# A change to a kernel

A Trainium2 kernel in Tile. Each change is traced through the code before it is run; then its result is given, and at the end why.

## The inputs

From the reference program:

~~~python
D_MODEL = 2048
BATCH = 1
SEQ = 128
DEPTH = 2
DEC_BATCH = 1
DEC_SEQ = 128
PAST_LEN = 128
GRID_W = 64
H_RET = 8
DK_RET = 128
DV_RET = 128
D_RET = H_RET * DV_RET
H_ATT = 8
H_KV = 2
G_ATT = H_ATT // H_KV
DH_ATT = 128
D_ATT = H_ATT * DH_ATT
D_MIX = D_RET + D_ATT
D_IN = 2 * H_RET * DK_RET + 2 * H_RET * DV_RET + H_ATT * DH_ATT + 2 * H_KV * DH_ATT
WINDOW = 128
BLOCK = 128
D_FF = 5632
CONV_W = 3
N_MOD = 6
ROPE_BASE = 10000.0
EPS = 1e-6
NEG_INF = -1e30
kernel_name = "hybrid_retention_swa_prefix_dit_step"
_drawn_inputs = setup_inputs
def setup_inputs(seed: int = 0) -> dict:
    key = jax.random.key(seed)
    ks = jax.random.split(key, 20)
    f32 = jnp.float32
    nrm = lambda k, shape, s: jax.random.normal(k, shape, f32) * s
    base_decay = jnp.log1p(-(2.0 ** (-5.0 - jnp.arange(H_RET, dtype=f32))))
    return {
        "x_prompt": nrm(ks[0], (BATCH, SEQ, D_MODEL), 1.0),
        "x_sample": nrm(ks[1], (DEC_BATCH, DEC_SEQ, D_MODEL), 1.0),
        "cache_k": nrm(ks[2], (DEC_BATCH, DEPTH, H_KV, PAST_LEN, DH_ATT), 1.0),
        "cache_v": nrm(ks[3], (DEC_BATCH, DEPTH, H_KV, PAST_LEN, DH_ATT), 1.0),
        "state_ret": nrm(ks[4], (DEC_BATCH, DEPTH, 2, H_RET, DK_RET, DV_RET), 0.1),
        "c": nrm(ks[5], (DEC_BATCH, D_MODEL), 1.0),
        "c_ctx": nrm(ks[6], (D_MODEL,), 1.0),
        "w_mod": nrm(ks[7], (DEPTH, D_MODEL, N_MOD * D_MODEL), 0.5 * D_MODEL ** -0.5),
        "b_mod": nrm(ks[8], (DEPTH, N_MOD * D_MODEL), 0.02),
        "w_in": nrm(ks[9], (DEPTH, D_MODEL, D_IN), D_MODEL ** -0.5),
        "w_out": nrm(ks[10], (DEPTH, D_MIX, D_MODEL), D_MIX ** -0.5),
        "ret_log_decay": base_decay * (1.0 + nrm(ks[11], (DEPTH, 2, H_RET), 0.05)),
        "ret_gn": 1.0 + nrm(ks[12], (DEPTH, D_RET), 0.02),
        "att_sink": nrm(ks[13], (DEPTH, H_ATT), 0.5),
        "w_up": nrm(ks[14], (DEPTH, D_MODEL, 2 * D_FF), D_MODEL ** -0.5),
        "conv_w": nrm(ks[15], (DEPTH, CONV_W, 2 * D_FF), CONV_W ** -0.5),
        "conv_b": nrm(ks[16], (DEPTH, 2 * D_FF), 0.02),
        "w_down": nrm(ks[17], (DEPTH, D_FF, D_MODEL), D_FF ** -0.5),
        "final_gain": 1.0 + nrm(ks[18], (D_MODEL,), 0.02),
    }
def setup_inputs(seed=0):
    import zlib
    import numpy as np
    out = dict(_drawn_inputs(seed))
    spreads = {}
    factors = {'cache_k': 2.903,
     'state_ret': 2.98,
     'ret_gn': 8.0,
     'att_sink': 8.0,
     'conv_b': 7.386,
     'final_gain': 2.843}
    for name, (base, spread) in spreads.items():
        noise = np.random.default_rng([zlib.crc32(name.encode()), seed]).standard_normal(out[name].shape)
        drawn = base * np.exp(spread * noise) if base else spread * noise
        out[name] = __import__('jax').numpy.asarray(drawn.astype(out[name].dtype))
    for name, factor in factors.items():
        out[name] = (out[name] * factor).astype(out[name].dtype)
    return out
~~~

## The kernel

This version passes the check below.

~~~python
from collections import deque
from contextlib import ExitStack
import concourse.bass as bass
import concourse.tile as tile
from concourse import mybir
from concourse._compat import with_exitstack
F32 = mybir.dt.float32
F32R = mybir.dt.float32r
BF16 = mybir.dt.bfloat16
AF = mybir.ActivationFunctionType
ALU = mybir.AluOpType
AX = mybir.AxisListType
P = 128
D = 2048
KC = D // P
DEPTH = 2
NH = 8
FF = 5632
FC = FF // P
EPS = 1e-6
SCALE = 128 ** -0.5
PIECE = 8
UNIT = 8
MUNIT = 16
LOOK = 3
RAWB = 5
MODB = 3
THIRDS = ((0, 16), (16, 16), (32, 12))
_C = {}
_n = 0
for _name, _w in (("ident", 128), ("bmod", DEPTH * 96), ("perm", 128), ("cos", 128), ("sin", 128), ("diff", 128),
                  ("idx", 4), ("convw", DEPTH * 3 * 2 * FC),
                  ("convb", DEPTH * 2 * FC), ("gn", DEPTH * NH), ("gain", KC), ("sink", DEPTH * NH),
                  ("lgd", DEPTH * 2 * NH)):
    _C[_name] = (_n, _w)
    _n += _w
NCST = _n
WIDE = 8
WNAME = {"kv": "w_in", "q": "w_in", "ret": "w_in", "out": "w_out", "up": "w_up", "down": "w_down"}
def build_work():
    groups, items = [], []
    def add(kind, l, ns, kcs, **kw):
        groups.append(dict(kind=kind, l=l, ns=ns, kcs=kcs, key=f"{WNAME[kind]}{l}", parts=1, **kw))
        return len(groups) - 1
    def item(gi, kcs, part=0, major=0):
        order = [(i, kc) for kc in kcs[:major] for i in range(4)]
        order += [(i, kc) for i in range(4) for kc in kcs[major:]]
        items.append(dict(g=gi, order=order, part=part))
    def duo(ga, gb):
        order = [(i, kc) for kc in full[:12] for i in range(8)]
        order += [(i + k, kc) for i in range(0, 8, 2) for k in range(2) for kc in full[12:]]
        items.append(dict(g=ga, gb=gb, order=order, part=0))
    full = list(range(KC))
    mix = list(range(8, 16)) + list(range(8))
    for l in range(DEPTH):
        heads = [add("kv", l, [40, 41, 42, 43], full)]
        heads += [add("q", l, [32 + 4 * g + i for i in range(4)], full, g=g) for g in range(2)]
        heads += [add("ret", l, [h, 8 + h, 16 + h, 24 + h], full, h=h) for h in range(NH)]
        if l == 0:
            for q in range(3):
                for gi in heads[:WIDE]:
                    groups[gi]["parts"] = 4
                    item(gi, full[4 * q:4 * q + 4], q)
            for i in (0, 1, 2, 8, 3, 4, 9, 5, 6, 7, 10):
                item(heads[i], full[12:] if i < WIDE else full, 3 if i < WIDE else 0)
        else:
            duo(heads[0], heads[1])
            for gi in heads[2:]:
                item(gi, full)
        for j in range(4):
            item(add("out", l, [4 * j + i for i in range(4)], mix), mix, major=12 if j == 0 else 0)
        for t, (c0, nc_) in enumerate(THIRDS):
            for c in range(c0, c0 + nc_, 2):
                gi = add("up", l, [c, FC + c, c + 1, FC + c + 1], full, c=c, c0=c0)
                if c == 2:
                    duo(gi - 1, gi)
                elif c > 2:
                    item(gi, full)
            kcs = list(range(nc_))
            for j in range(4):
                gi = add("down", l, [4 * j + i for i in range(4)], kcs, c0=c0, last=t == len(THIRDS) - 1)
                item(gi, kcs, major=nc_ - 4 if j == 0 else 0)
    pieces, units, length = [], [], {}
    for it in items:
        g = groups[it["g"]]
        key = g["key"]
        for a in range(0, len(it["order"]), PIECE):
            if not units or units[-1]["key"] != key or units[-1]["n"] == UNIT:
                if units:
                    pieces[-1]["lastp"] = True
                units.append(dict(key=key, n=0, off=length.get(key, 0), tiles=[]))
            u = units[-1]
            tiles = it["order"][a:a + PIECE]
            pieces.append(dict(u=len(units) - 1, a=u["n"], it=it, first=a == 0, tiles=tiles, lastp=False))
            base = g.get("c0", 0) if g["kind"] == "down" else 0
            ns = g["ns"] + (groups[it["gb"]]["ns"] if "gb" in it else [])
            u["tiles"] += [(base + kc, ns[n]) for n, kc in tiles]
            u["n"] += PIECE
            length[key] = length.get(key, 0) + PIECE
    pieces[-1]["lastp"] = True
    return groups, items, pieces, units, length
MU = KC * KC // MUNIT
PESEQ = [(0, 2), (0, 3)]
QSTART = [(0, 1 - i // 2, b) for b in range(4) for i in (0, 2)]
QMID = [(1, 2, 1), (1, 2, 2), (1, 2, 3)]
QNORM = {("up", 0): (0, 5, 0), ("kv", 1): (1, 2, 0), ("up", 1): (1, 5, 0)}
QSEQ = QSTART + QMID + list(QNORM.values())
DVESEQ = [(l, v, u) for l, v, n in ((0, 4, 0), (0, 5, 4), (1, 1, 0), (1, 0, 0), (1, 4, 0), (1, 3, 0), (1, 5, 4))
          for u in range(n, KC)]
DSHARE = {"kv": 0.38, "q": 0.38, "ret": 0.38, "out": 0.42, "up": 0.36, "down": 0.42}
@with_exitstack
def body(ctx: ExitStack, tc: tile.TileContext, io):
    nc = tc.nc
    groups, items, pieces, units, _ = build_work()
    events = []
    mods = [("mod", (l, v, u)) for l, v in PESEQ for u in range(MU)]
    mods += [("modq", (*q, h)) for q in QMID for h in range(MU // 4)]
    dots = [(*d, k) for d in DVESEQ for k in range(2)]
    issued = [0, 0]
    gstart = {}
    for j, p in enumerate(pieces):
        g = groups[p["it"]["g"]]
        gstart.setdefault((g["kind"], g["l"]), j)
        g.setdefault("first", j)
    def mod_event():
        if issued[0] < len(mods):
            events.append(mods[issued[0]])
            issued[0] += 1
    def dot_event():
        if issued[1] < len(dots):
            l, v, u, k = dots[issued[1]]
            events.append(("dot", (l, v, u, k)))
            if (u, k) == (KC - 1, 1):
                events.append(("dend", (l, v)))
            issued[1] += 1
    ahead = 3 * 2 * WIDE
    knots = [(ahead - 5, 0), (gstart["out", 0], 3 * MU // 2), (gstart["up", 0] - 6, 2 * MU), (gstart["kv", 1] + 16, 2 * MU),
             (gstart["out", 1] - 2, 11 * MU // 4)]
    def quota(j, knots):
        if j <= knots[0][0]:
            return 0
        for (a, x), (b, y) in zip(knots, knots[1:]):
            if j <= b:
                return x + (y - x) * (j - a) // (b - a)
        return knots[-1][1]
    first_use = {0: "kv", 1: "kv", 2: "out", 3: "up", 4: "up", 5: "down"}
    due = [gstart[first_use[v], l] - 6 for l, v, u, k in dots]
    room = [0.0] * len(pieces)
    for j, p in enumerate(pieces):
        g = groups[p["it"]["g"]]
        ends = any(gstart[k] - 6 < j <= gstart[k] + 12 for k in QNORM)
        if not ends:
            if j >= gstart["out", 0]:
                room[j] = DSHARE[g["kind"]]
            elif j >= ahead or j >= 2 * WIDE and j % (2 * WIDE) >= 11:
                room[j] = 0.3
    plan, credit, nd = [0] * len(pieces), 0.0, 0
    for j in range(len(pieces)):
        while nd < len(dots) and due[nd] <= j:
            plan[j], nd = plan[j] + 1, nd + 1
        rate = max([sum(x <= d for x in due[nd:]) / max(sum(room[j:d]), 0.1) for d in sorted(set(due[nd:]))], default=0)
        credit = min(credit + room[j] * rate, 2.0)
        if room[j] and nd < len(dots) and (nd % 2 or credit >= 1):
            plan[j], credit, nd = 1, credit - 1, nd + 1
        if j + 1 < len(pieces) and room[j] and not room[j + 1] and nd % 2:
            plan[j], nd = plan[j] + 1, nd + 1
    def startup(b, i):
        for h in range(MU // 8):
            events.append(("modq", (0, 1 - i // 2, b, MU // 8 * (i % 2) + h)))
    for i in range(4):
        startup(0, i)
        if i == 1:
            events.append(("norm1", None))
        if i == 2:
            events.append(("norm2", None))
    events.append(("hu", (0, 0, range(0, 4))))
    events.append(("fin", None))
    events.append(("presplit", 1))
    events.append(("h", (0, 0, range(0, 4))))
    events.append(("presplit", LOOK))
    events.append(("tables", 0))
    nq = 2 * WIDE
    for j, p in enumerate(pieces):
        g = groups[p["it"]["g"]]
        kind, l = g["kind"], g["l"]
        if "gb" in p["it"] and p["first"]:
            w = 0 if kind == "kv" else 1
            start = j
            q = QNORM[kind, l]
            events.append(("modq", (*q, 1)))
            events.append(("norm1", None))
            for h in range(2, 4):
                events.append(("modq", (*q, h)))
            events.append(("norm2", None))
            for k in range(2):
                events.append(("h", (l, w, range(k, k + 1))))
            chunks = deque(range(2, KC))
        for (k, n), q in QNORM.items():
            if j == gstart[k, n] - 4:
                events.append(("modq", (*q, 0)))
        hs = []
        if "gb" in p["it"]:
            if (j - start) % 3 != 2:
                for _ in range(2):
                    if chunks:
                        hs.append(chunks.popleft())
            if hs:
                hs = (l, w, hs)
        events.append(("piece", (j, hs)))
        if j < 3 * nq:
            q, i = divmod(j, nq)
            if i in (0, 4, 7, 10):
                startup(q + 1, (0, 4, 7, 10).index(i))
            if i == 11:
                events.append(("fin", None))
            if i in (11, 13):
                events.append(("h2", (0, 0, 4 * q + i - 7)))
        if j >= ahead - 5 and not hs and issued[0] + 1 < quota(j, knots):
            mod_event()
            mod_event()
        for _ in range(plan[j]):
            dot_event()
    events.append(("norm1", None))
    events.append(("norm2", None))
    loads = {"main": [("main", i) for i in range(len(units))], "mod": []}
    def need(key):
        if key not in loads["mod"]:
            loads["mod"].append(key)
    for ev, arg in events:
        if ev in ("mod", "modq"):
            need((ev, arg))
        elif ev == "dot":
            need(("dot", arg[:3]))
    one = ctx.enter_context(tc.tile_pool(name="one", bufs=1))
    wp = ctx.enter_context(tc.tile_pool(name="wp", bufs=RAWB))
    vp = ctx.enter_context(tc.tile_pool(name="vp", bufs=MODB))
    sp_ = ctx.enter_context(tc.tile_pool(name="split", bufs=LOOK + 1))
    gp = ctx.enter_context(tc.tile_pool(name="grp", bufs=11))
    tp = ctx.enter_context(tc.tile_pool(name="tmp", bufs=1))
    ps_m = ctx.enter_context(tc.tile_pool(name="ps_m", bufs=5, space=bass.MemoryType.PSUM))
    ps_x = ctx.enter_context(tc.tile_pool(name="ps_x", bufs=2, space=bass.MemoryType.PSUM))
    ps_d = ctx.enter_context(tc.tile_pool(name="ps_d", bufs=1, space=bass.MemoryType.PSUM))
    cst = one.tile([P, NCST], F32, name="cst")
    xT = one.tile([P, KC, 256], F32, name="xT")
    hT = one.tile([P, KC, 512], F32R, name="hT")
    sc = one.tile([P, 2 * KC + 30], F32, name="sc")
    ones = one.tile([P, P], F32, name="ones")
    mean = one.tile([P, 1], F32, name="mean")
    mhalf = one.tile([P, 2], F32, name="mhalf")
    acc = one.tile([P, 2, D], F32, name="cbc")
    hua = one.tile([P, 4, 256], F32, name="hua")
    ssq = one.tile([P, 256], F32, name="ssq")
    rb = one.tile([P, 256], F32, name="rb")
    KT = one.tile([P, 2, 3, P], F32, name="KT")
    vtok = one.tile([P, 3, 2, P], F32, name="vtok")
    Dt = one.tile([P, NH, P], F32, name="Dt")
    dec = one.tile([P, 4, NH], F32, name="dec")
    def C(name, lo=0, n=None):
        o, w = _C[name]
        n = w - lo if n is None else n
        return cst[:, o + lo:o + lo + n]
    ident = C("ident")
    def aux():
        return ps_x.tile([P, 512], F32, tag="x", name="aux")
    modT = {}
    raw, nload, held = {}, {"main": 0, "mod": 0}, {"main": 0, "mod": 0}
    def pump():
        while nload["mod"] < len(loads["mod"]) and held["mod"] < MODB:
            key = loads["mod"][nload["mod"]]
            t = vp.tile([P, MUNIT * P], F32, tag="vec", name="vec")
            src = io["w_" + key[0]]
            if key[0] == "dot":
                at = (DVESEQ.index(key[1]),)
            else:
                at = ((PESEQ if key[0] == "mod" else QSEQ).index(key[1][:-1]), key[1][-1])
            for i in at:
                src = src[i]
            nc.sync.dma_start(t, src)
            raw[key] = t
            nload["mod"] += 1
            held["mod"] += 1
        while nload["main"] < len(units) and held["main"] < RAWB and nload["mod"] >= MU // 2:
            i = nload["main"]
            u = units[i]
            n = u["n"] * P
            t = wp.tile([P, UNIT * P], F32, tag="raw", name="raw")
            src = io[u["key"]][u["off"] * P * P:(u["off"] + u["n"]) * P * P]
            nc.sync.dma_start(t[:, :n], src.rearrange("(p f) -> p f", p=P))
            raw["main", i] = t
            nload["main"] += 1
            held["main"] += 1
    def done(key):
        held["main" if key[0] == "main" else "mod"] -= 1
        del raw[key]
        pump()
    md = [None]
    for l in range(DEPTH):
        modT[l] = one.tile([P, 6, KC, 2], F32, tag="modT", name="modT", bufs=2)
    def new_mod():
        md[0] = ps_d.tile([P, 512], F32, name="md")
    def close_mod(ps, l, v, b=None):
        mod_fin()
        ev = tp.tile([P, 512], F32, tag="t2", name="mev", bufs=4)
        nc.scalar.copy(ev, ps)
        def fin(ps):
            if b is None:
                dst = modT[l][:, v, :, :]
                bias = C("bmod", l * 96 + v * KC, KC).rearrange("p (j c) -> p c j", j=4)
                nc.vector.tensor_tensor(dst.rearrange("p (j c) s -> p c j s", j=4),
                                        ps.rearrange("p (c j s) -> p c j s", c=4, j=4)[:, :, :, 0:2],
                                        bias.unsqueeze(3).to_broadcast([P, 4, 4, 2]), op=ALU.add)
            else:
                dst = modT[l][:, v, 4 * b:4 * b + 4, :]
                nc.vector.tensor_reduce(dst, ps.rearrange("p (c j s) -> p c s j", c=4, j=4)[:, :, 0:2, :], axis=AX.X,
                                        op=ALU.add)
                bias = C("bmod", l * 96 + v * KC + 4 * b, 4)
                nc.vector.tensor_tensor(dst, dst, bias.unsqueeze(2).to_broadcast([P, 4, 2]), op=ALU.add)
            if v in (1, 4):
                nc.vector.tensor_scalar_add(dst, dst, 1.0)
        pend.append((fin, ev))
    def emit_modq(l, v, b, h):
        key = ("modq", (l, v, b, h))
        t = raw[key]
        if h == 0:
            new_mod()
        nk = 4 * KC // MU
        for i in range(nk):
            kc = nk * h + i
            j = kc % 4
            nc.tensor.matmul(md[0][32 * j:32 * j + 32, :], sc[:, 2 * kc:2 * kc + 32], t[:, 512 * i:512 * i + 512],
                             start=kc < 4, stop=kc >= 12)
        done(key)
        if h == MU // 4 - 1:
            close_mod(md[0], l, v, b)
    def emit_mod(l, v, u):
        key = ("mod", (l, v, u))
        t = raw[key]
        if u == 0:
            new_mod()
        for j in range(4):
            nc.tensor.matmul(md[0][32 * j:32 * j + 32, :], sc[:, 2 * u:2 * u + 32], t[:, 512 * j:512 * j + 512],
                             start=u == 0, stop=u == MU - 1)
        done(key)
        if u == MU - 1:
            close_mod(md[0], l, v)
    def emit_dot(l, v, u, k):
        key = ("dot", (l, v, u))
        nc.vector.scalar_tensor_tensor(hua.rearrange("p c t -> p (c t)").bitcast(BF16), raw[key], 1.0, acc[:, k, :],
                                       op0=ALU.mult, op1=ALU.mult, accum_out=modT[l][:, v, u, k:k + 1])
        if k == 1:
            done(key)
    def end_dots(l, v):
        u = min(d[2] for d in DVESEQ if d[:2] == (l, v))
        dst = modT[l][:, v, u:, :]
        bias = C("bmod", l * 96 + v * KC + u, KC - u)
        nc.vector.tensor_tensor(dst, dst, bias.unsqueeze(2).to_broadcast([P, KC - u, 2]), op=ALU.add)
        if v in (1, 4):
            nc.vector.tensor_scalar_add(dst, dst, 1.0)
    def cond_task():
        nc.scalar.dma_start(acc, io["cb"])
        for _ in range(4):
            yield
        for k in range(2):
            for i in range(2):
                c = acc[:, k, 1024 * i:1024 * i + 1024]
                nc.scalar.activation(c, c, AF.Silu)
            yield
    pend = []
    def mod_fin():
        if not pend:
            return
        fin, ev = pend.pop()
        ps = aux()
        for i in range(4):
            nc.tensor.transpose(ps[:, P * i:P * i + P], ev[:, P * i:P * i + P], ident)
        fin(ps)
    side = deque()
    def step_side():
        mod_fin()
        while side:
            t = side[0]
            if len(side) > 1 and t[1] and side[1][1] and t[2] > side[1][2] + 3:
                t = side[1]
            try:
                next(t[0])
                t[2] += 1
                return
            except StopIteration:
                side.remove(t)
    def add_side(task, twin=False):
        side.append([task, twin, 0])
    hi_t, lo_t = {}, {}
    nsplit = [0]
    def split_upto(n):
        while nsplit[0] < min(n, len(pieces)):
            j = nsplit[0]
            p = pieces[j]
            key = ("main", p["u"])
            r = raw[key][:, p["a"] * P:(p["a"] + PIECE) * P]
            hi = sp_.tile([P, PIECE * P], F32R, tag="hi", name="hi")
            lo = sp_.tile([P, PIECE * P], F32R, tag="lo", name="lo")
            nc.scalar.copy(hi, r)
            nc.vector.tensor_tensor(lo, r, hi.bitcast(F32), op=ALU.subtract)
            hi_t[j], lo_t[j] = hi, lo
            if p["lastp"]:
                done(key)
            nsplit[0] += 1
    def square(kc):
        x = xT[:, kc, :]
        if kc == 0:
            nc.scalar.activation(ssq, x, AF.Square)
        else:
            t = tp.tile([P, 256], F32, tag="t1", name="sq", bufs=3)
            nc.scalar.activation(t, x, AF.Square)
            if kc == KC - 1:
                diag[0] = t
            else:
                nc.vector.tensor_tensor(ssq, ssq, t, op=ALU.add)
    def chunks(t):
        return t.rearrange("p s (k t) -> p (s k) t", t=256)
    def square_out(kc):
        square(kc)
        nc.scalar.activation(chunks(acc)[:, kc, :], xT[:, kc, :], AF.Copy, scale=C("gain", kc, 1))
    def once(f, *args):
        f(*args)
        yield
    diag = [None]
    def norm1():
        ps = aux()
        for s in range(2):
            for t in (ssq, diag[0]):
                nc.tensor.matmul(ps[:, s:s + 1], t[:, P * s:P * s + P], mean, start=t is ssq, stop=t is not ssq)
        ms = tp.tile([P, 2], F32, tag="ms", name="ms")
        nc.vector.tensor_scalar_add(ms, ps[:, 0:2], EPS)
        rs = tp.tile([P, 2], F32, tag="rs", name="rs")
        nc.gpsimd.tensor_tensor(rs, ms, mhalf, op=ALU.pow)
        dg = tp.tile([P, 256], F32, tag="t1", name="dg", bufs=3)
        nc.vector.tensor_scalar_mul(dg[:, 0:P], ident, rs[:, 0:1])
        nc.scalar.activation(dg[:, P:256], ident, AF.Copy, scale=rs[:, 1:2])
        diag[0] = dg
    def norm2():
        ps = aux()
        nc.tensor.matmul(ps[:, 0:256], ones, diag[0], start=True, stop=True)
        nc.scalar.copy(rb, ps[:, 0:256])
        return ps
    hu = {}
    def emit_hu(l, w, kcs, ahead=True):
        m = modT[l]
        for kc in kcs:
            if ahead:
                u = hua[:, kc % 4, :]
            else:
                u = tp.tile([P, 256], F32, tag="t1", name="hu", bufs=3)
            hu[kc] = u
            for s in range(2):
                a = slice(P * s, P * s + P)
                nc.vector.scalar_tensor_tensor(u[:, a], xT[:, kc, a], m[:, 3 * w + 1, kc, s:s + 1], rb[:, a],
                                               op0=ALU.mult, op1=ALU.mult)
    def emit_h2(l, w, kc, between=lambda: None):
        m = modT[l]
        t = tp.tile([P, 2, 256], F32, tag="t2", name="ht", bufs=4)
        nc.vector.tensor_tensor(t, xT[:, kc:kc + 2, :], rb.unsqueeze(1).to_broadcast([P, 2, 256]), op=ALU.mult)
        between()
        for i in range(2):
            for s in range(2):
                a = slice(P * s, P * s + P)
                nc.scalar.activation(t[:, i, a], t[:, i, a], AF.Identity, bias=m[:, 3 * w, kc + i, s:s + 1],
                                     scale=m[:, 3 * w + 1, kc + i, s:s + 1])
        hi = hT[:, kc:kc + 2, 0:256]
        nc.scalar.copy(hi, t)
        nc.vector.tensor_tensor(hT[:, kc:kc + 2, 256:512], t, hi.bitcast(F32), op=ALU.subtract)
    def emit_h(l, w, kcs, between=None):
        m = modT[l]
        emit_hu(l, w, [kc for kc in kcs if kc not in hu], ahead=False)
        us = [hu.pop(kc) for kc in kcs]
        if between:
            between()
        for kc, u in zip(kcs, us):
            for s in range(2):
                a = slice(P * s, P * s + P)
                sh = m[:, 3 * w, kc, s:s + 1]
                nc.scalar.activation(hT[:, kc, a], u[:, a], AF.Identity, bias=sh)
        for kc, u in zip(kcs, us):
            for s in range(2):
                a = slice(P * s, P * s + P)
                sh = m[:, 3 * w, kc, s:s + 1]
                nc.vector.scalar_tensor_tensor(hT[:, kc, 256 + P * s:384 + P * s], u[:, a], sh,
                                               hT[:, kc, a].bitcast(F32), op0=ALU.add, op1=ALU.subtract)
    cur = {}
    def emit_piece(j):
        p = pieces[j]
        it = p["it"]
        gi = it["g"]
        g = groups[gi]
        if g["parts"] > 1:
            wide_piece(j, p, gi, g)
            return
        if "gb" in it:
            duo_piece(j, p, it)
            return
        if p["first"]:
            cur.clear()
            cur["ps"] = [None] * 4
            cur["n"] = [0] * 4
        nk = len(it["order"]) // 4
        fin = []
        c = cur["n"]
        for i, (n, kc) in enumerate(p["tiles"]):
            single = g["ns"][n] >= KC - 2 and last_add(g)
            if halves(j, g):
                src = Y(kc) if g["kind"] == "down" else hT[:, kc, :]
                if cur["ps"][n] is None:
                    cur["ps"][n] = ps_m.tile([P, 512], F32, tag="m", name="acc")
                out = cur["ps"][n]
                c[n] += 1
                nc.tensor.matmul(out, hi_t[j][:, P * i:P * i + P], src, start=c[n] == 1, stop=False,
                                 skip_group_check=True)
                nc.tensor.matmul(out[:, 0:256], lo_t[j][:, P * i:P * i + P], src[:, 0:256], start=False,
                                 stop=c[n] == nk, skip_group_check=True)
                if c[n] == nk:
                    fin.append((n, out, single))
                continue
            b = n if single else n // 2 * 2
            if cur["ps"][b] is None:
                cur["ps"][b] = ps_m.tile([P, 512], F32, tag="m", name="acc")
            out = cur["ps"][b][:, 256 * (n - b):256 * (n - b) + 256]
            c[n] += 1
            src = Y(kc) if g["kind"] in ("out", "down") else hT[:, kc, :]
            triple(out, j, i, src, c[n] == 1 and n == b, c[n] == nk)
            if c[n] == nk and (single or n % 2 == 1):
                fin.append((n, cur["ps"][b], single))
            if i == PIECE // 2 - 1 and len(side) > 1:
                step_side()
        del hi_t[j], lo_t[j]
        for n, ps, single in fin:
            if halves(j, g):
                if n % 2 == 0:
                    cur["r"] = tp.tile([P, 512], F32, tag="t2", name="r", bufs=4)
                r = cur["r"][:, 256 * (n % 2):256 * (n % 2) + 256]
                t = tp.tile([P, 256], F32, tag="t1", name="tb", bufs=3)
                nc.scalar.copy(t, ps[:, 256:512])
                nc.vector.tensor_tensor(r, ps[:, 0:256], t, op=ALU.add)
                if single:
                    evac_one(g, g["ns"][n], r)
                elif n % 2 == 1:
                    evac(gi, g, n, cur["r"])
            elif single:
                evac_one(g, g["ns"][n], ps)
            else:
                evac(gi, g, n, ps)
        run_later()
    def wide_piece(j, p, gi, g):
        n0, part = p["tiles"][0][0], p["it"]["part"]
        ps = ps_m.tile([P, 512], F32, tag="m", name="acc")
        for i, (n, kc) in enumerate(p["tiles"]):
            out = ps[:, 256 * (n - n0):256 * (n - n0) + 256]
            k = kc % 4
            triple(out, j, i, hT[:, kc, :], k == 0, k == 3)
            if i == PIECE // 2 - 1 and len(side) > 1:
                step_side()
        del hi_t[j], lo_t[j]
        if part == 0:
            if n0 == 0:
                grp[gi] = gp.tile([P, 4, 256], F32, tag="g4", name="grp")
            nc.scalar.copy(grp[gi][:, n0:n0 + 2, :], ps.rearrange("p (n t) -> p n t", n=2))
        else:
            r = grp[gi][:, n0:n0 + 2, :]
            nc.vector.tensor_tensor(r, ps.rearrange("p (n t) -> p n t", n=2), r, op=ALU.add)
        if part == g["parts"] - 1 and n0 == 2:
            start_task(gi, g)
    def triple(out, j, i, src, first, last):
        hi, lo = (t[j][:, P * i:P * i + P] for t in (hi_t, lo_t))
        nc.tensor.matmul(out, hi, src[:, 0:256], start=first, stop=False, skip_group_check=True)
        nc.tensor.matmul(out, hi, src[:, 256:512], start=False, stop=False, skip_group_check=True)
        nc.tensor.matmul(out, lo, src[:, 0:256], start=False, stop=last, skip_group_check=True)
    def duo_piece(j, p, it):
        if p["first"]:
            cur.clear()
            cur["ps"] = [ps_m.tile([P, 512], F32, tag="m", name="acc") for _ in range(4)]
        for i, (n, kc) in enumerate(p["tiles"]):
            out = cur["ps"][n // 2][:, 256 * (n % 2):256 * (n % 2) + 256]
            triple(out, j, i, hT[:, kc, :], kc == 0 and n % 2 == 0, kc == KC - 1)
        del hi_t[j], lo_t[j]
        n, kc = p["tiles"][-1]
        if kc == KC - 1:
            gi = it["gb"] if n >= 4 else it["g"]
            evac(gi, groups[gi], n % 4, cur["ps"][n // 2])
        run_later()
    def start_task(gi, g):
        kind, l, r = g["kind"], g["l"], grp.pop(gi)
        if kind == "kv":
            add_side(kv_task(l, r))
        elif kind == "q":
            add_side(q_task(l, g["g"], r))
        elif kind == "ret":
            add_side(ret_task(l, g["h"], r), True)
    ytile = {}
    def Y(kc, new=False):
        if new and kc // 2 not in ytile:
            ytile[kc // 2] = gp.tile([P, 2, 512], F32R, tag="g4", name="ypair")
        return ytile[kc // 2][:, kc % 2, :]
    grp = {}
    later, fresh = [], []
    def run_later():
        for t in list(later):
            if next(t, None) is None:
                later.remove(t)
        later.extend(fresh)
        fresh.clear()
    def halves(j, g):
        return g["l"] == DEPTH - 1 and g["kind"] in ("up", "down") and g["first"] >= gstart["down", DEPTH - 1]
    def last_add(g):
        return g["kind"] == "out" or g["kind"] == "down" and g["last"]
    def evac_one(g, nt, ps):
        l, v = g["l"], 2 if g["kind"] == "out" else 5
        for s in range(2):
            a = slice(P * s, P * s + P)
            nc.vector.scalar_tensor_tensor(xT[:, nt, a], ps[:, a], modT[l][:, v, nt, s:s + 1], xT[:, nt, a],
                                           op0=ALU.mult, op1=ALU.add)
        fresh.append(once(square_out if g["kind"] == "down" and l == DEPTH - 1 else square, nt))
        if nt == KC - 1:
            ytile.clear()
    def evac(gi, g, n, ps):
        kind, l = g["kind"], g["l"]
        pv = ps.rearrange("p (n t) -> p n t", n=2)
        if kind == "up":
            c = g["c"] + n // 2
            fresh.append(ffn_pair(l, pv, c, c - g["c0"]))
        elif kind in ("kv", "q", "ret"):
            if n == 1:
                grp[gi] = gp.tile([P, 4, 256], F32, tag="g4", name="grp")
            nc.scalar.copy(grp[gi][:, n - 1:n + 1, :], pv)
            if n == 3:
                start_task(gi, g)
        else:
            nt = g["ns"][n - 1]
            v = 2 if kind == "out" else 5
            t = tp.tile([P, 512], F32, tag="t2", name="gx", bufs=4)
            tv = t.rearrange("p (n t) -> p n t", n=2)
            for i in range(2):
                for s in range(2):
                    nc.scalar.activation(tv[:, i, P * s:P * s + P], pv[:, i, P * s:P * s + P], AF.Copy,
                                         scale=modT[l][:, v, nt + i, s:s + 1])
            nc.vector.tensor_tensor(xT[:, nt:nt + 2, :], tv, xT[:, nt:nt + 2, :], op=ALU.add)
            for i in range(2):
                if last_add(g):
                    fresh.append(once(square_out if kind == "down" and l == DEPTH - 1 else square, nt + i))
            if nt + 1 == KC - 1:
                ytile.clear()
            if nt == 0 and kind == "down" and g["last"] and l + 1 < DEPTH:
                add_side(layer_tables(l + 1))
    def ffn_pair(l, pv, c, ca):
        o = []
        cv = tp.tile([P, 2, 2, P], F32, tag="t2", name="cv", bufs=4)
        for k in range(2):
            f = c + k * FC
            src = pv[:, k, :].rearrange("p (s t) -> p s t", s=2)
            t = cv[:, k, :, :]
            w = C("convw", (l * 3 + 1) * 2 * FC + f, 1)
            nc.scalar.activation(t, src, AF.Identity, bias=C("convb", l * 2 * FC + f, 1), scale=w)
        yield True
        for k in range(2):
            f = c + k * FC
            src = pv[:, k, :].rearrange("p (s t) -> p s t", s=2)
            t = cv[:, k, :, :]
            w = [C("convw", (l * 3 + j) * 2 * FC + f, 1) for j in range(3)]
            nc.vector.scalar_tensor_tensor(t[:, :, 1:P], src[:, :, 0:P - 1], w[0], t[:, :, 1:P],
                                           op0=ALU.mult, op1=ALU.add)
            nc.vector.scalar_tensor_tensor(t[:, :, 0:P - 1], src[:, :, 1:P], w[2], t[:, :, 0:P - 1],
                                           op0=ALU.mult, op1=ALU.add)
            o.append(t.rearrange("p s t -> p (s t)"))
        yield True
        nc.scalar.activation(o[0], o[0], AF.Silu)
        nc.vector.tensor_tensor(o[1], o[0], o[1], op=ALU.mult)
        yield True
        split_act(ca, o[1])
    def split_act(kc, src):
        y = Y(kc, True)
        nc.scalar.copy(y[:, 0:256], src)
        nc.vector.tensor_tensor(y[:, 256:512], src, y[:, 0:256].bitcast(F32), op=ALU.subtract)
    def layer_tables(l):
        for d in range(2):
            lg = C("lgd", (2 * l + d) * NH, NH)
            nc.vector.tensor_scalar_mul(dec[:, d, :], lg, C("idx", d, 1))
            nc.vector.tensor_scalar_mul(dec[:, 2 + d, :], lg, C("idx", 2 + d, 1))
        nc.scalar.activation(dec, dec, AF.Exp)
        nc.vector.tensor_scalar_mul(dec[:, 2:4, :], dec[:, 2:4, :], SCALE)
        yield
        for h in range(NH):
            t = tp.tile([P, 256], F32, tag="t1", name="dtmp", bufs=3)[:, 0:P]
            nc.vector.tensor_scalar(Dt[:, h, :], C("diff"), 0.0, C("lgd", 2 * l * NH + h, 1), op0=ALU.max,
                                    op1=ALU.mult)
            nc.vector.tensor_scalar(t, C("diff"), 0.0, C("lgd", (2 * l + 1) * NH + h, 1), op0=ALU.min,
                                    op1=ALU.mult)
            nc.vector.tensor_tensor(Dt[:, h, :], Dt[:, h, :], t, op=ALU.subtract)
            yield
        nc.scalar.activation(Dt, Dt, AF.Exp)
        nc.vector.tensor_tensor(Dt, Dt, ident.unsqueeze(1).to_broadcast([P, NH, P]), op=ALU.add)
        yield
    def rope(dst, src, n):
        ps = aux()
        v = ps[:, 0:n * P].rearrange("p (n t) -> p n t", n=n)
        nc.tensor.matmul(v, C("perm"), src, start=True, stop=True)
        t = tp.tile([P, 4, P], F32, tag="t2", name="rt", bufs=4)[:, 0:n, :]
        nc.vector.tensor_tensor(t, v, C("sin").unsqueeze(1).to_broadcast([P, n, P]), op=ALU.mult)
        nc.vector.tensor_tensor(dst, src, C("cos").unsqueeze(1).to_broadcast([P, n, P]), op=ALU.mult)
        nc.vector.tensor_tensor(dst, dst, t, op=ALU.add)
    def kv_task(l, r):
        nc.scalar.dma_start(KT[:, :, 2, :], io["cache_kT"][l])
        nc.scalar.dma_start(vtok[:, 2, :, :], io["cache_v"][l])
        yield
        nc.scalar.dma_start(io["new_kT"][l], r[:, 0:2, 0:P])
        nc.scalar.dma_start(io["new_vT"][l], r[:, 2:4, 0:P])
        rope(KT[:, :, 1, :], r[:, 0:2, P:256], 2)
        nc.scalar.copy(KT[:, :, 0, :], r[:, 0:2, 0:P])
        ps = aux()
        for s in range(2):
            for k in range(2):
                nc.tensor.transpose(ps[:, (2 * s + k) * P:(2 * s + k + 1) * P], r[:, 2 + k, P * s:P * s + P], ident)
        nc.scalar.copy(vtok[:, 0:2, :, :], ps.rearrange("p (s k d) -> p s k d", s=2, k=2))
        yield
    def q_task(l, g, r):
        yield
        rope(r[:, :, P:256], r[:, :, P:256], 4)
        yield
        batches = ((0, range(4)), (1, range(2)), (1, range(2, 4)))
        prs = {}
        def scores(j):
            s, heads = batches[j]
            nh = len(heads)
            nb = 4 // nh
            ps = aux()
            for i, h in enumerate(heads):
                rhs = KT[:, g, 0, :] if s == 0 else KT[:, g, 1:3, :]
                nc.tensor.matmul(ps[:, i * nb * P:(i + 1) * nb * P], r[:, h, P * s:P * s + P], rhs,
                                 start=True, stop=True)
            sv = ps.rearrange("p (h k) -> p h k", h=nh)
            st = tp.tile([P, 5, 4], F32, tag="st", name="st", bufs=2)
            mx, es, sm, rc, nm = (st[:, i, 0:nh] for i in range(5))
            sink = C("sink", l * NH + 4 * g + heads[0], nh)
            nc.vector.tensor_reduce(mx, sv, axis=AX.X, op=ALU.max)
            nc.vector.scalar_tensor_tensor(mx, mx, SCALE, sink, op0=ALU.mult, op1=ALU.max)
            nc.vector.tensor_tensor(es, sink, mx, op=ALU.subtract)
            nc.vector.tensor_scalar_mul(nm, mx, -1.0)
            pr = tp.tile([P, 512], F32, tag="t2", name="pr", bufs=4)
            pv = pr.rearrange("p (h k) -> p h k", h=nh)
            nc.scalar.activation(es, es, AF.Exp)
            for i in range(nh):
                nc.scalar.activation(pv[:, i, :], sv[:, i, :], AF.Exp, bias=nm[:, i:i + 1], scale=SCALE,
                                     accum_out=sm[:, i:i + 1])
            prs[j] = pr, pv, sm, es, rc, nh, nb
        def norm(j):
            pr, pv, sm, es, rc, nh, nb = prs[j]
            nc.vector.tensor_tensor(sm, sm, es, op=ALU.add)
            nc.vector.reciprocal(rc, sm)
            nc.vector.tensor_tensor(pv, pv, rc.unsqueeze(2).to_broadcast([P, nh, nb * P]), op=ALU.mult)
            prs[j] = pr
        def flip(j):
            pr = prs.pop(j)
            ps = aux()
            for i in range(4):
                nc.tensor.transpose(ps[:, P * i:P * i + P], pr[:, P * i:P * i + P], ident)
            pt = tp.tile([P, 512], F32, tag="t2", name="pt", bufs=4)
            nc.scalar.copy(pt, ps)
            prs[j, "t"] = pt
        def mix(j):
            s, heads = batches[j]
            nh = len(heads)
            nb = 4 // nh
            ps = aux()
            o = ps[:, 0:nh * P].rearrange("p (h t) -> p h t", h=nh)
            ptv = prs.pop((j, "t")).rearrange("p (h b t) -> p h b t", h=nh, b=nb)
            for b in range(nb):
                nc.tensor.matmul(o, vtok[:, s + b, g, :], ptv[:, :, b, :], start=b == 0, stop=b == nb - 1)
            for i in range(0, nh, 2):
                c = 8 + 4 * g + heads[i]
                Y(c, True)
                yt = ytile[c // 2]
                hi = yt[:, :, P * s:P * s + P]
                nc.scalar.copy(hi, o[:, i:i + 2, :])
                nc.vector.tensor_tensor(yt[:, :, 256 + P * s:384 + P * s], o[:, i:i + 2, :], hi.bitcast(F32),
                                        op=ALU.subtract)
        for step in ([(scores, 0)], [(scores, 1)], [(norm, 0)], [(norm, 1)], [(flip, 0)], [(scores, 2), (mix, 0)],
                     [(flip, 1), (norm, 2)], [(mix, 1)], [(flip, 2)], [(mix, 2)]):
            for f, j in step:
                f(j)
            yield
    s0 = {}
    horder = []
    for it in items:
        g = groups[it["g"]]
        if g["kind"] == "ret" and it["part"] == g["parts"] - 1:
            horder.append((g["l"], g["h"]))
    def load_s0(i):
        if i >= len(horder):
            return
        l, h = horder[i]
        s0[l, h] = gp.tile([P, 2, P], F32, tag="s0", name="s0", bufs=2)
        nc.scalar.dma_start(s0[l, h], io["state"][l, h])
    def ret_task(l, h, r):
        yield
        q, k, v = (r[:, i, :] for i in range(3))
        ps = aux()
        for s in range(2):
            a = slice(P * s, P * s + P)
            nc.tensor.matmul(ps[:, a], k[:, a], q[:, a], start=True, stop=True)
            nc.tensor.transpose(ps[:, 256 + P * s:384 + P * s], v[:, a], ident)
        ra = tp.tile([P, 4, P], F32, tag="t2", name="ra", bufs=4)
        st, vt = ra[:, 0:2, :], ra[:, 2:4, :]
        nc.vector.scalar_tensor_tensor(st, ps[:, 0:256].rearrange("p (s t) -> p s t", s=2), SCALE,
                                       Dt[:, h, :].unsqueeze(1).to_broadcast([P, 2, P]), op0=ALU.mult, op1=ALU.mult)
        nc.scalar.copy(vt, ps[:, 256:512].rearrange("p (s t) -> p s t", s=2))
        ps2 = aux()
        nc.tensor.transpose(ps2[:, 0:P], k[:, 0:P], ident)
        rk = tp.tile([P, 4, P], F32, tag="t2", name="rk", bufs=4)
        kt, vd = rk[:, 0, :], rk[:, 1:3, :]
        nc.scalar.copy(kt, ps2[:, 0:P])
        nc.scalar.activation(r[:, 3, :], r[:, 3, :], AF.Silu)
        yield
        for d in range(2):
            nc.vector.tensor_scalar_mul(vd[:, d, :], vt[:, 0, :], dec[:, 2 + d, h:h + 1])
        ps = aux()
        for s in range(2):
            nc.tensor.matmul(ps[:, P * s:P * s + P], st[:, s, :], vt[:, s, :], start=True, stop=True)
        nc.tensor.matmul(ps[:, 256:512], q[:, P:256], s0[l, h], start=True, stop=True)
        ro = tp.tile([P, 4, P], F32, tag="t2", name="ro", bufs=4)
        o, kv = ro[:, 0:2, :], ro[:, 2:4, :]
        load_s0(horder.index((l, h)) + 2)
        nc.scalar.copy(o, ps[:, 0:256].rearrange("p (s t) -> p s t", s=2))
        for d in range(2):
            nc.vector.scalar_tensor_tensor(o[:, 1, :], ps[:, 256 + P * d:384 + P * d], dec[:, d, h:h + 1], o[:, 1, :],
                                           op0=ALU.mult, op1=ALU.add)
        yield
        ps = aux()
        nc.tensor.matmul(ps[:, 0:256], kt, vd, start=True, stop=True)
        nc.scalar.copy(kv, ps[:, 0:256].rearrange("p (s t) -> p s t", s=2))
        nc.scalar.dma_start(io["new_state"][l, h], kv)
        bs = tp.tile([P, 2, 6], F32, tag="bs", name="bs")
        ag = tp.tile([P, 2, 2], F32, tag="ag", name="ag")
        rs = tp.tile([P, 2], F32, tag="grs", name="grs")
        for s in range(2):
            nc.vector.bn_stats(bs[:, s, :], o[:, s, :])
        for s in range(2):
            nc.vector.bn_aggr(ag[:, s, :], bs[:, s, :])
        nc.vector.tensor_scalar_add(rs, ag[:, :, 1], EPS)
        nc.gpsimd.tensor_tensor(rs, rs, mhalf, op=ALU.pow)
        yield
        for s in range(2):
            nc.vector.tensor_scalar(o[:, s, :], o[:, s, :], ag[:, s, 0:1], rs[:, s:s + 1], op0=ALU.subtract,
                                    op1=ALU.mult)
        yield
        ps = aux()
        for s in range(2):
            nc.tensor.transpose(ps[:, P * s:P * s + P], o[:, s, :], ident)
        yf = tp.tile([P, 256], F32, tag="t1", name="ry", bufs=3)
        nc.vector.scalar_tensor_tensor(yf, ps[:, 0:256], C("gn", l * NH + h, 1), r[:, 3, :], op0=ALU.mult,
                                       op1=ALU.mult)
        split_act(h, yf)
        yield
    with tc.manual_schedule():
        nc.gpsimd.memset(sc, 0.0)
        nc.sync.dma_start(sc[:, 0:2 * KC], io["cc"])
        pump()
        early = _C["perm"][0]
        nc.scalar.dma_start(cst[:, :early], io["cst"][:, :early])
        for i in range(2):
            nc.scalar.dma_start(xT[:, 8 * i:8 * i + 8, :], io["xT"][:, 8 * i:8 * i + 8, :])
        nc.gpsimd.memset(ones, 1.0)
        nc.gpsimd.memset(mean, 1.0 / D)
        nc.gpsimd.memset(mhalf, -0.5)
        nc.scalar.activation(sc[:, 0:2 * KC], sc[:, 0:2 * KC], AF.Silu)
        for kc in range(KC):
            square(kc)
        for ev, arg in events:
            if ev == "mod":
                emit_mod(*arg)
            elif ev == "dot":
                emit_dot(*arg)
            elif ev == "dend":
                end_dots(*arg)
            elif ev == "modq":
                emit_modq(*arg)
            elif ev == "presplit":
                split_upto(arg)
            elif ev == "fin":
                mod_fin()
            elif ev == "norm1":
                while later or fresh:
                    run_later()
                norm1()
                mod_fin()
            elif ev == "norm2":
                norm2()
            elif ev == "tables":
                nc.scalar.dma_start(cst[:, early:], io["cst"][:, early:])
                load_s0(0)
                load_s0(1)
                add_side(layer_tables(arg))
                add_side(cond_task())
            elif ev == "hu":
                emit_hu(*arg)
            elif ev == "h2":
                emit_h2(*arg)
            elif ev == "h":
                emit_h(*arg)
            else:
                j, hs = arg
                if hs:
                    emit_h2(hs[0], hs[1], hs[2][0], lambda: split_upto(j + LOOK + 1))
                else:
                    split_upto(j + LOOK + 1)
                emit_piece(j)
                step_side()
        for i, (a, b) in enumerate(((0, 1), (1, 4), (4, 8), (8, 12), (12, 16))):
            nc.vector.tensor_tensor(xT[:, a:b, :], chunks(acc)[:, a:b, :],
                                    rb.unsqueeze(1).to_broadcast([P, b - a, 256]), op=ALU.mult)
            (nc.sync, nc.scalar)[i % 2].dma_start(io["yT"][:, a:b, :], xT[:, a:b, :])
def layout(inputs):
    import numpy as np
    a = {k: np.asarray(v) for k, v in inputs.items()}
    f = np.float32
    arrays = {}
    groups, _, _, units, length = build_work()
    for key, n in length.items():
        arrays[key] = np.empty(n * P * P, f)
    tiled = {}
    for u in units:
        key = u["key"]
        if key not in tiled:
            w = a[key[:-1]][int(key[-1])]
            tiled[key] = w.reshape(w.shape[0] // P, P, w.shape[1] // P, P)
        t = tiled[key][[k for k, _ in u["tiles"]], :, [n for _, n in u["tiles"]], :]
        arrays[key][u["off"] * P * P:(u["off"] + u["n"]) * P * P] = t.transpose(1, 0, 2).reshape(-1)
    wm = a["w_mod"].reshape(DEPTH, MU // 4, 4 * KC // MU, P, 6, 4, 512)
    arrays["w_modq"] = np.stack([wm[l, :, :, :, v, b].transpose(0, 2, 1, 3).reshape(MU // 4, P, MUNIT * P) for l, v, b in QSEQ])
    wm = a["w_mod"].reshape(DEPTH, MU, KC // MU, P, 6, D)
    arrays["w_mod"] = np.stack([wm[l, :, :, :, v].transpose(0, 2, 1, 3).reshape(MU, P, MUNIT * P) for l, v in PESEQ])
    wm = a["w_mod"].reshape(DEPTH, D, 6, KC, P)
    arrays["w_dot"] = np.stack([wm[l, :, v, u].T for l, v, u in DVESEQ])
    arrays["cb"] = np.ascontiguousarray(np.broadcast_to(np.stack([a["c_ctx"].reshape(D), a["c"].reshape(D)]), (P, 2, D)))
    xp = a["x_prompt"].reshape(P, KC, P).transpose(2, 1, 0)
    xs = a["x_sample"].reshape(P, KC, P).transpose(2, 1, 0)
    arrays["xT"] = np.ascontiguousarray(np.concatenate([xp, xs], axis=2))
    arrays["cache_kT"] = np.ascontiguousarray(a["cache_k"][0].transpose(0, 3, 1, 2))
    arrays["cache_v"] = np.ascontiguousarray(a["cache_v"][0].transpose(0, 2, 1, 3))
    arrays["state"] = np.ascontiguousarray(a["state_ret"][0].transpose(0, 2, 3, 1, 4))
    cst = np.zeros((P, NCST), f)
    def put(name, v):
        o, w = _C[name]
        cst[:, o:o + w] = np.asarray(v, f).reshape(P, w)
    i = np.arange(P)
    put("ident", np.eye(P))
    j = i % 64
    perm = np.zeros((P, P))
    low = j < 32
    perm[i[low] + 32, i[low]] = -1.0
    perm[i[~low] - 32, i[~low]] = 1.0
    put("perm", perm)
    inv = f(10000.0) ** (-np.arange(32, dtype=f) / f(32))
    ang_r = (i // 64).astype(f)[:, None] * inv
    ang_c = (i % 64).astype(f)[:, None] * inv
    ang = np.concatenate([ang_r, ang_r, ang_c, ang_c], axis=1)
    put("cos", np.cos(ang).T)
    put("sin", np.sin(ang).T)
    put("diff", i[None, :] - i[:, None])
    put("idx", np.stack([i + 1, P - i, P - 1 - i, i], axis=1))
    put("bmod", a["b_mod"].reshape(DEPTH * 96, P).T)
    put("convw", a["conv_w"].reshape(-1, P).T)
    put("convb", a["conv_b"].reshape(-1, P).T)
    put("gn", a["ret_gn"].reshape(-1, P).T)
    put("gain", a["final_gain"].reshape(-1, P).T)
    put("sink", np.broadcast_to(a["att_sink"].reshape(-1), (P, DEPTH * NH)))
    put("lgd", np.broadcast_to(a["ret_log_decay"].reshape(-1), (P, DEPTH * 2 * NH)))
    arrays["cst"] = cst
    cc = np.stack([a["c_ctx"].reshape(KC, P).T, a["c"].reshape(KC, P).T], axis=2)
    arrays["cc"] = np.ascontiguousarray(cc.reshape(P, 2 * KC))
    return arrays
OUTS = {
    "yT": (P, KC, 256),
    "new_kT": (DEPTH, P, 2, P),
    "new_vT": (DEPTH, P, 2, P),
    "new_state": (DEPTH, NH, P, 2, P),
}
def kernel(**inputs):
    import numpy as np
    import concourse.bacc as bacc
    from concourse.bass_utils import run_bass_kernel_spmd
    nc = bacc.Bacc("TRN2", target_bir_lowering=False, num_devices=1, dynamic_dma_scratch_size=1024)
    arrays = {f"in_{k}": v for k, v in layout(inputs).items()}
    io = {}
    for k, v in arrays.items():
        io[k[3:]] = nc.dram_tensor(k, v.shape, mybir.dt.from_np(v.dtype), kind="ExternalInput").ap()
    for k, s in OUTS.items():
        io[k] = nc.dram_tensor(f"out_{k}", s, F32, kind="ExternalOutput").ap()
    with tile.TileContext(nc) as tc:
        body(tc, io)
    r = run_bass_kernel_spmd(nc, [arrays], core_ids=[0])
    res = {k: np.asarray(r.results[0][f"out_{k}"]) for k in OUTS}
    y = res["yT"].transpose(2, 1, 0).reshape(256, D)
    nk = res["new_kT"].transpose(0, 2, 3, 1)[None]
    nv = res["new_vT"].transpose(0, 2, 3, 1)[None]
    ns = res["new_state"].transpose(0, 3, 1, 2, 4)[None]
    out = (y[None, :P], y[None, P:], nk, nv, ns)
    return tuple(np.ascontiguousarray(o) for o in out)
~~~

## The check

Each version is built for the chip and then run in the instruction-level simulator with its race detector on. The run must end, and the outputs must be finite and agree with the reference within bounds. A version can fail by a data race, a semaphore race, a deadlock, NaN or inf, wrong values, a read of memory that it has not written, or a refusal by the build. The simulator fills memory that was never written with NaN and refuses most reads of bytes that still belong to an earlier tile. Tile gives a tile its slot at its first write; tiles of one tag take their slots in the order in which the code first writes them, while other ready work may be reordered; a deadlock over slots is found when the kernel is built.

## Change 1, to the kernel above

~~~diff
--- before.py
+++ after.py
@@ -237,8 +237,8 @@
     sp_ = ctx.enter_context(tc.tile_pool(name="split", bufs=LOOK + 1))
     gp = ctx.enter_context(tc.tile_pool(name="grp", bufs=11))
     tp = ctx.enter_context(tc.tile_pool(name="tmp", bufs=1))
-    ps_m = ctx.enter_context(tc.tile_pool(name="ps_m", bufs=5, space=bass.MemoryType.PSUM))
-    ps_x = ctx.enter_context(tc.tile_pool(name="ps_x", bufs=2, space=bass.MemoryType.PSUM))
+    ps_m = ctx.enter_context(tc.tile_pool(name="ps_m", bufs=4, space=bass.MemoryType.PSUM))
+    ps_x = ctx.enter_context(tc.tile_pool(name="ps_x", bufs=3, space=bass.MemoryType.PSUM))
     ps_d = ctx.enter_context(tc.tile_pool(name="ps_d", bufs=1, space=bass.MemoryType.PSUM))
     cst = one.tile([P, NCST], F32, name="cst")
     xT = one.tile([P, KC, 256], F32, name="xT")
@@ -585,6 +585,9 @@
         if kc == KC - 1:
             gi = it["gb"] if n >= 4 else it["g"]
             evac(gi, groups[gi], n % 4, cur["ps"][n // 2])
+            if groups[gi]["kind"] == "up":
+                for _ in range(2):
+                    next(fresh[-1])
         run_later()
     def start_task(gi, g):
         kind, l, r = g["kind"], g["l"], grp.pop(gi)
@@ -818,7 +821,7 @@
         nc.scalar.activation(r[:, 3, :], r[:, 3, :], AF.Silu)
         yield
         for d in range(2):
-            nc.vector.tensor_scalar_mul(vd[:, d, :], vt[:, 0, :], dec[:, 2 + d, h:h + 1])
+            nc.scalar.activation(vd[:, d, :], vt[:, 0, :], AF.Copy, scale=dec[:, 2 + d, h:h + 1])
         ps = aux()
         for s in range(2):
             nc.tensor.matmul(ps[:, P * s:P * s + P], st[:, s, :], vt[:, s, :], start=True, stop=True)
@@ -844,10 +847,12 @@
             nc.vector.bn_aggr(ag[:, s, :], bs[:, s, :])
         nc.vector.tensor_scalar_add(rs, ag[:, :, 1], EPS)
         nc.gpsimd.tensor_tensor(rs, rs, mhalf, op=ALU.pow)
+        nm = tp.tile([P, 2], F32, tag="gnm", name="gnm")
+        nc.gpsimd.tensor_tensor(nm, ag[:, :, 0], rs, op=ALU.mult)
+        nc.gpsimd.tensor_scalar_mul(nm, nm, -1.0)
         yield
         for s in range(2):
-            nc.vector.tensor_scalar(o[:, s, :], o[:, s, :], ag[:, s, 0:1], rs[:, s:s + 1], op0=ALU.subtract,
-                                    op1=ALU.mult)
+            nc.scalar.activation(o[:, s, :], o[:, s, :], AF.Identity, bias=nm[:, s:s + 1], scale=rs[:, s:s + 1])
         yield
         ps = aux()
         for s in range(2):
~~~

### Trace

**Step 1. The diff, hunk by hunk.**
- Pools: `ps_m` goes from 5 to 4 bufs (tag `m`), `ps_x` from 2 to 3 (tag `x`), and `ps_d` stays at 1.
- `duo_piece`: after `evac` of an `up` pair, the newest `ffn_pair` generator in `fresh` is advanced twice.
- `ret_task`, `vd`: DVE multiply becomes an ACT `Copy` with pointer scale `dec`.
- `ret_task`, norm: new tile `nm` (tag `gnm`, bufs 1), written by two gpsimd ops. The `o` normalisation becomes ACT `Identity` with bias `nm` and scale `rs`.

**Step 2. PSUM space.** Each tile is [P, 512] F32, which is 2 KiB or one bank. 4 + 3 + 1 = 8 banks, exactly what the PSUM page of the Trainium skill gives. The allocation fits.

**Step 3. The `vd` hunk.** `vt` is `ra[:, 2:4, :]`, written by `nc.scalar.copy` one step earlier. `dec` is [P, 4, NH] F32, so `dec[:, 2 + d, h:h + 1]` is [P, 1]. All operands are SBUF F32, and ACT takes a pointer scale. The readers of `vd` are matmuls after the next yield. The hunk is legal with the same values.

**Step 4. The `nm` hunk.** `ag[:, :, 0]` is [P, 2] with step 2, `rs` is [P, 2], and both are in SBUF. nm = -(mean·rs), and rs·o + nm = (o - mean)·rs, which matches the removed formula up to rounding. Gpsimd touches no PSUM. The same cores own the same partitions across these ops, and Tile adds the waits. Could `gnm` with one buf be overtaken by a twin task? `nm` is written in the fourth advance of a `ret_task` and read in the fifth. `step_side` moves to `side[1]` only when `t[2] > side[1][2] + 3`. With A at 4 and B at 0, B takes one step, then A takes its fifth. B reaches its own fourth only after A has gone further. `grs` and `ag` have that same lifetime. The tag growth is 32 bytes. No fault appears.

**Step 5. The generator advance.** `ffn_pair` yields after its ACT reads, after its DVE conv reads, and after the Silu and product. Two `next` calls consume the first two stages, so all PSUM reads of the pair are issued at once. `fresh[-1]` is the generator just appended, because `evac` of kind `up` appends exactly one. `run_later` later gives Silu, then `split_act`. The values are unchanged, and `cv` (tag `t2`, 4 bufs) lives for less time than it would otherwise.

**Step 6. Duo with 4 banks.** `duo_piece` creates four `acc` tiles and its first piece (kc 0, i 0..7) writes all four. Who holds a bank then? Before the `kv` duo of layer 1 come `down` groups, and before an `up` duo come `out` groups; both are read immediately in `evac` or `evac_one`. After the `up` duo, the c=4 item takes one bank in its first piece. Hunk 2 has already issued the duo's reads. Question closed by the two `next(fresh[-1])` calls.

**Step 7. Ordinary `up` items.** There are 64 tiles, hence 8 pieces. Pair 0 fills pieces 0 to 3 and pair 1 pieces 4 to 7. A pair that completes at the end of piece p enters `fresh` and moves to `later`. ACT reads its bank at the end of p+1 and DVE reads it at the end of p+2. So pair 0 is last read at the end of piece 5. At most two banks are open in steady state.

**Step 8. Transition from `up` to `down`, layer 0.** `halves` is false here because `g["l"]` is 0. `down` j=0 has major 12 (8 in the last third), so its first piece opens banks for b=0 and b=2. With the last `up` pair still unread that makes 3, which fits in 4.

**Step 9. The same transition in layer 1.** `halves` asks for `g["l"] == DEPTH - 1`, kind `up` or `down`, and `g["first"] >= gstart["down", DEPTH - 1]`. The first `down` group has equality, so it is true. There each n gets its own bank: `if cur["ps"][n] is None: cur["ps"][n] = ps_m.tile(...)`. With nc_ = 16 and major = 12, the order begins (0,0), (1,0), (2,0), (3,0), (0,1) and so on. The first piece J therefore first-writes four `m` tiles, none of which can finish before the major part ends.

What is held at that time? Piece J-1 is the last of `up` c=14, whose `first` is below `gstart["down", 1]`, so it is not in halves form. It goes through `emit_piece`, not `duo_piece`, so hunk 2 does not advance it. Its pair 1 went to `fresh`, then `later`. Its first ACT reads are issued at the end of J and its DVE conv reads at the end of J+1. That is 1 held + 4 wanted = 5 banks, and the pool now has 4.

**Step 10. Can that wait resolve itself?** The (3,0) matmul in J needs the bank of the c=15 pair. Its ACT reads come after J's matmuls in the code but do not need them. The DVE reads
`nc.vector.scalar_tensor_tensor(t[:, :, 1:P], src[:, :, 0:P - 1], ...)`
come in `run_later` at the end of J+1. Before them, `split_upto(J + 1 + LOOK + 1)` emits the split of piece J+4: `nc.scalar.copy(hi, r)` and the DVE subtract into `lo`. The split pool has LOOK + 1 = 4 bufs, so those `hi` and `lo` tiles take piece J's slots, which are free only when J's matmuls have read them.

J's matmuls from (3,0) on wait for the DVE conv reads. Those sit behind the `lo` subtract of J+4 on VectorE, which the PSUM page calls strict FIFO. That subtract waits for J's matmuls, closing the cycle. The code is under `tc.manual_schedule()`, so the written order is what counts. Even without the split tiles, the slot is requested in written order before its last reader is issued.

**Step 11. Remaining places.** Later `up` items in layer 1 are in halves form: `nc.scalar.copy(t, ps[:, 256:512])` and the add read the bank in the same piece. Later `down` starts then have 4 free banks. `ps_x` only gained a buffer. No wrong value or illegal operand was found elsewhere.

**Step 12. Weighing.** The one fault is at the first `down` piece of layer 1: five live accumulators against four slots, with the last reader ordered behind work that waits on the blocked matmul. It depends on no timing. The build should report a slot deadlock before any simulation. The only doubt is whether the builder may move the conv reads ahead of the split.

Verdict before the run: it deadlocks (chance of passing: 5 in 100).

### Result

The version deadlocked.

~~~text
DeadlockException: Deadlock detected!
Tile acc_21357 (needed by I-21358, InstMatmult from kernel.py::516) is waiting for a slot of tag 'm' of pool 'ps_m' (bufs=4); all of that tag's slots are held by acc_21215, acc_21348, acc_21351, acc_21354.
Tile hi_21371 (needed by I-21373, InstTensorCopy from kernel.py::402) is waiting for a slot of tag 'hi' (without tag= or offset=, a tile's tag is its name) of pool 'split' (bufs=4); all of that tag's slots are held by hi_21243, hi_21277, hi_21309, hi_21342.
Tile raw_21375 (needed by I-21376, InstDMACopy from kernel.py::288) is waiting for a slot of tag 'raw' (without tag= or offset=, a tile's tag is its name) of pool 'wp' (bufs=5); all of that tag's slots are held by raw_21213, raw_21247, raw_21281, raw_21313, raw_21346.
If the tiles on a line above must be live at the same time, raise bufs= for their tag or give some of them another tag.
  line 1000, in kernel: with tile.TileContext(nc) as tc:
~~~

## Trying a fix

Steps 9 and 10 found it: acc_21357 is the fourth accumulator of layer 1's first down piece, acc_21215 the c=15 pair, and hi_21371 the blocked split. The repair tried issues that pair's conv reads before the piece, as hunk 2 does for duos, keeping 4 banks.

~~~diff
--- before.py
+++ after.py
@@ -549,4 +549,7 @@
             else:
                 evac(gi, g, n, ps)
+                if j + 1 == gstart["down", DEPTH - 1]:
+                    for _ in range(2):
+                        next(fresh[-1])
         run_later()
     def wide_piece(j, p, gi, g):
~~~

The c=15 pair's ACT and DVE reads are now issued before the down piece asks for four banks, so all four can be free. The pair's cv tile coexists with the c=14 one, two of the four t2 slots, and no tile is added. Later layer 1 items read their banks in the finishing piece. The remaining risk is a fault in simulation that the deadlock hid, such as in the ACT forms of ret_task. Chance of passing: 90 in 100.

The patched version passed the check.

The run confirms the patched version in the simulator, not on a chip. The patch cures the fault for the check: the c=15 pair's reads are issued before the `down` piece that opens four banks. All of the change is kept, including four `m` banks. Given up is one pair's deferral: its conv reads now stand ahead of the next split on VectorE. The code shows no other place to mend. No run tested a hunk alone.

## Why change 1 failed

The rule comes from the message and the code: a slot is free only after its tile's last reader, and that reader must not be issued behind work that waits for the slot. Deferring a pair's reads to `run_later` breaks it only where the next piece wants every bank, and only the `halves` form of `down` does so after a deferred pair. Before the change the fifth bank of `ps_m` protected the same lines, with 1 + 4 = 5.

On a chip. The build stops while the instructions are being ordered, so no program exists and nothing reaches a chip.

The trace in hindsight. The forecast was right. Step 9 decided it with five banks against four, and step 10 closed the cycle through the split pool. The patched version passed with four banks and four split slots, so issuing the pair's reads earlier is enough.

Step 4 is false in "`grs` and `ag` have that same lifetime": after the change `ag` is last read by the `nm` multiply in the fourth advance, and only `rs` and `nm` reach the fifth. The conclusion there stands.

Step 10's "Even without the split tiles" is a guess, not run: with more split slots nothing printed holds the conv reads back.

Step 6 credits the `next(fresh[-1])` calls, yet without them two banks held plus one opened is 3, which fits in 4.

The result settles the doubt in step 12: the builder did not move the conv reads ahead of the split.

To carry over. When a PSUM tag loses a slot, count live accumulators at each change of work type, adding those whose last read is deferred to a later piece. Then check whether that read is issued behind work that waits on the blocked matmuls.
